# A change to a kernel

A Trainium2 kernel in raw Bass. Each change is traced through the code before it is run; then its result is given, and at the end why.

## The inputs

From the reference program:

~~~python
D_MODEL = 1024
BATCH = 1
SEQ = 256
DEPTH = 2
HEAD_DIM = 64
EPS = 1e-6
N_BRANCH = 3
CONV_WIDTH = D_MODEL
CONV_KERNEL = 31
RET_HEADS = 4
RET_QK_DIM = D_MODEL // RET_HEADS
RET_V_DIM = 2 * RET_QK_DIM
RET_CHUNK = 128
RET_THETA = 10000.0
ATTN_HEADS = D_MODEL // HEAD_DIM
ATTN_KV_HEADS = 4
ATTN_WINDOW = 128
ATTN_BLOCK = 128
ROPE_THETA = 500000.0
ROPE_DIM = HEAD_DIM // 4
IN_SPLITS = (
    2 * CONV_WIDTH,
    CONV_WIDTH,
    RET_HEADS * RET_QK_DIM,
    RET_HEADS * RET_QK_DIM,
    RET_HEADS * RET_V_DIM,
    RET_HEADS * RET_V_DIM,
    ATTN_HEADS * HEAD_DIM,
    ATTN_KV_HEADS * HEAD_DIM,
    ATTN_KV_HEADS * HEAD_DIM,
    ATTN_HEADS * HEAD_DIM,
    N_BRANCH * D_MODEL,
)
IN_WIDTH = sum(IN_SPLITS)
D_MIX = D_MODEL
N_Q_HEADS = 8
N_KV_HEADS = 2
GQA_GROUP = N_Q_HEADS // N_KV_HEADS
D_ATTN = N_Q_HEADS * HEAD_DIM
D_KV = N_KV_HEADS * HEAD_DIM
WINDOW = 128
ATT_BLOCK = 128
N_BUCKETS = 32
MAX_DISTANCE = 128
D_CONV = D_MIX // 4
CONV_WIDTH_2 = 3
def setup_inputs(seed=0):
    out = dict(first_inputs(seed))
    for name, value in second_inputs(seed + 1).items():
        if name != "x":
            out[name + "_2"] = value
    return out
def setup_inputs(seed=0):
    import zlib
    import numpy as np
    out = dict(_drawn_inputs(seed))
    spreads = {}
    factors = {'conv_b': 4.766,
     'conv_ln_g': 7.603,
     'conv_ln_b': 8.0,
     'q_norm_g': 8.0,
     'k_norm_g': 8.0,
     'attn_sink': 8.0,
     'norm1_g_2': 6.029,
     'norm2_g_2': 8.0,
     'q_norm_g_2': 8.0,
     'k_norm_g_2': 8.0,
     'attn_sink_2': 22.073,
     'sgu_b_2': 8.0,
     'out_norm_g_2': 6.944}
    for name, (base, spread) in spreads.items():
        noise = np.random.default_rng([zlib.crc32(name.encode()), seed]).standard_normal(out[name].shape)
        drawn = base * np.exp(spread * noise) if base else spread * noise
        out[name] = __import__('jax').numpy.asarray(drawn.astype(out[name].dtype))
    for name, factor in factors.items():
        out[name] = (out[name] * factor).astype(out[name].dtype)
    return out
~~~

## The kernel

This version passes the check below. Parts that the changes do not touch are left out, as marked.

~~~python
import numpy as np
from contextlib import ExitStack
import concourse.bass as bass
from concourse import mybir
F32 = mybir.dt.float32
F32R = mybir.dt.float32r
U32 = mybir.dt.uint32
ACT = mybir.ActivationFunctionType
ALU = mybir.AluOpType
AX = mybir.AxisListType
P = 128
DEPTH = 2
D = 1024
# ... lines 14 to 24 left out
class Plan:
    def __init__(self):
        self.steps, self.units, self.slots = [], 0, 0
    def add(self, name, kind, j=0, units=0, slots=0):
        self.steps.append(dict(name=name, kind=kind, j=j, u=self.units, nu=units, n=self.slots, ns=slots))
# ... lines 30 to 83 left out
            pl.add(name, "A", c, 2, 2)
        pl.add("attn_values", "T", pair, slots=1)
    pl.add("attn_act", "T")
    for c in range(2):
        half_units("w_attn_out", CH * c)
        pl.add("out2", "A", c, 2, 2)
    pl.add("decays", "T")
    def rgate(c):
        half_units("w_in", RG + CH * c)
        pl.add("rgate", "A", c, 2, 2)
    rgate(0)
    pl.add("ret_scores", "T", 0)
    rgate(1)
    pl.add("ret_values", "T", 0, slots=2)
    pl.add("ret_scores", "T", 1)
    rgate(2)
    pl.add("ret_out", "T", 0)
    pl.add("ret_values", "T", 1, slots=2)
    pl.add("ret_scores", "T", 2)
    rgate(3)
    pl.add("ret_out", "T", 1)
    pl.add("ret_values", "T", 2, slots=2)
    pl.add("ret_scores", "T", 3)
    for c in range(2):
        half_units("w_in", GL + 1024 + CH * c)
        pl.add("g1", "A", c, 2, 2)
    pl.add("ret_out", "T", 2)
    pl.add("ret_values", "T", 3, slots=2)
    pl.add("ret_out", "T", 3)
    for c in range(2):
        half_units("w_ret_out", CH * c, (0, 1024))
        pl.add("out1", "A", c, 4, 2)
    pl.add("merge_act", "T")
    for c in range(2):
        half_units("w_out", CH * c)
        pl.add("final", "A", c, 2, 2)
    assert len(src) == pl.units
    return pl, src
PLAN1, SRC1 = plan_first()
U1 = PLAN1.units
class Steps:
    def __init__(self, engine, sem):
        self.engine, self.sem, self.n = engine, sem, 0
    def step(self, ins):
        ins.then_inc(self.sem, 1)
        self.n += 1
        return self.n
    def wait(self, n=None):
        self.engine.wait_ge(self.sem, self.n if n is None else n)
    def link(self, ins):
        self.step(ins)
        self.wait()
def arena(nc, base):
    at = [base]
    def place(name, shape, dtype=F32, offset=None):
        size = 4
        for s in shape[1:]:
            size *= s
        if offset is None:
            offset = at[0]
            at[0] += (size + 31) // 32 * 32
        return nc.alloc_sbuf_tensor_at(name, shape, dtype, offset=offset)
    place.at = at
    return place
def fp32_pieces(w_hi, w_lo, x_hi, x_lo):
    return ((w_hi, x_hi), (w_hi, x_lo), (w_lo, x_hi))
CONSTS = dict(ident=128, cosr=256, sinr=256, mask=512, pos=512, neg=512, cosa=16, sina=16, iota=128, caus=128)
def const_offsets():
    at, out = 0, {}
    for k, n in CONSTS.items():
        out[k] = (at, n)
        at += n
    return out, at
COFF, CN = const_offsets()
P1 = dict(norm_g=8, dw=8 * TAPS, db=8, ln_g=8, ln_b=8, qg=64, kg=64, sink=16, decay=8)
def offsets(table):
    at, out = 0, {}
    for k, n in table.items():
        out[k] = (at, n)
        at += n
# ... lines 164 to 170 stand in the diff
def first_layer(nc, env, l, inp):
    x_dram = env["xd"]
    pb = arena(nc, env["base1"])
    Xr = pb("f_x", [P, NT, D])
    ada, c_row = Xr[:, 0, :], Xr[:, 1, :]
    n1 = COFF["iota"][0]
    CO = pb("f_const", [P, n1])
    PA = pb("f_par", [P, P1N])
    BG = pb("f_bgate", [P, D])
    con = {k: CO[:, a:a + n] for k, (a, n) in COFF.items() if a < n1}
    par = {k: PA[:, a:a + n] for k, (a, n) in P1OFF.items()}
    h_hi, h_lo = env["h_hi"], env["h_lo"]
    NRAW, NW = 2, 3
    raw = pb("f_raw", [P, NRAW, UNIT])
    w_hi = pb("f_whi", [P, NW, UNIT], F32R)
    w_lo = pb("f_wlo", [P, NW, UNIT], F32R)
    a_hi = pb("f_ahi", [P, KT, T], F32R)
    a_lo = pb("f_alo", [P, KT, T], F32R)
    ones = pb("f_ones", [P, P], offset=pb.at[0])
    merged = pb("f_merged", [P, NT, D])
    tg = pb("f_tg", [P, NT, D])
    tmp = pb("f_tmp", [P, 4, CH])
    stat = pb("f_stat", [P, 288 + HALF_MOD])
    minus_half = pb("f_mhalf", [P, 8])
    rt = pb("f_rt", [P, 2, P])
    conv_at = pb.at[0]
    VW = T + 2 * PADC
    vpad = pb("f_vpad", [P, KT, VW])
    cy = pb("f_cy", [P, KT, T])
    cg = pb("f_cg", [P, KT, T])
    rv = pb("f_rv", [P, NT, 2048], offset=conv_at)
    pt = pb("f_pt", [P, 2, CH], offset=conv_at + 16384)
    attn_at = pb.at[0]
    qT = pb("f_qT", [P, KT, T])
    kT = pb("f_kT", [P, 4, T])
    av = pb("f_av", [P, NT, T])
    ag = pb("f_ag", [P, NT, D])
    rg = pb("f_rg", [P, NT, 2048], offset=attn_at)
    rqT = pb("f_rqT", [P, KT, T])
    rkT = pb("f_rkT", [P, KT, T])
    assert pb.at[0] <= nc.sbuf_usable_end, (pb.at[0], nc.sbuf_usable_end)
    dec = pb("f_dec", [P, 2, CH], offset=conv_at + 16384)
    rog = pb("f_rog", [P, NT, CH], offset=conv_at + 20480)
    tmpx = tmp[:, :, :].rearrange("p (t a) n -> p t (a n)", t=NT)
    rtw = rt[:, :, :].rearrange("p a n -> p (a n)")
    tmpx8 = tmp[:, :, :].rearrange("p a (b n) -> p (a b) n", b=2)
    sm = tmp[:, :, :].rearrange("p (t a) n -> p t (a n)", t=2)
    qn = rqT[:, :, :].rearrange("p (t j b) n -> p t j (b n)", t=NT, j=2)
    kd = rkT[:, 0:4, :].rearrange("p (t b) n -> p t (b n)", t=NT)
    SS, RS, ASS, ARS, NMX, SUM, ES, RDEN, MV, RRS, BST, NSINK, MOD = (
        stat[:, a:b] for a, b in ((0, 2), (2, 4), (8, 56), (56, 104), (104, 136), (136, 168), (168, 200), (168, 200),
                                  (200, 216), (216, 224), (224, 272), (272, 288), (288, 288 + HALF_MOD)))
    with ExitStack() as cx:
        psA = cx.enter_context(nc.psum_tensor("f_psA", [P, 4, CH], F32))
        psS = cx.enter_context(nc.psum_tensor("f_psS", [P, 4, CH], F32))
        names = """in_x in_par in_bg raw0 raw1 hi_ready lo_ready unit_done acc_read small_ready small_read
            dve_step pool_step const_ready par_ready x_sq x_rstd x_norm h_hi_ready tanh_ready g_t
            a_sq a_ss a_rstd a_qn act_hi act_lo conv_y conv_sq conv_sd conv_u conv_t conv_p
            s_ready s_masked s_negmax s_exp s_sink pt_ready pt_read o_ready m_add
            decay_exp dec_arg dec_ready ro_ready r_var r_rstd r_og m_done x_done out_x in_crow in_ada ada_done out_mod""".split()
        S = {n: cx.enter_context(nc.semaphore("f_" + n)) for n in names}
        raw_in = [S["raw0"], S["raw1"]]
        steps = PLAN1.steps
        unit_step = {}
        for s in steps:
            for u in range(s["u"], s["u"] + s["nu"]):
                unit_step[u] = s
        by = {(s["name"], s["j"]): s for s in steps}
        small, m = {}, 0
        for name, count in (("norm", 4), ("tq0", 2), ("tq1", 2), ("tk", 2), ("conv", 2)):
            small[name] = m
            m += count
        m_attention = m
        small_after = {}
        for name, count in (("attn_act", 4), ("rs0", 1), ("rs1", 1), ("ro0", 2), ("rs2", 1), ("ro1", 2), ("rs3", 1), ("ro2", 2), ("ro3", 2),
                            ("merge_act", 4)):
            small_after[name] = m
            m += count
        small.update(small_after)
        def done(name, j=0):
            s = by[(name, j)]
            return s["u"] + s["nu"]
        def bias_of(branch):
            return inp["bgate"][bass.ds(l * 3 + branch, 1), :, :].rearrange("o p n -> p (o n)")
        with nc.Block() as block:
            @block.sync
            def _(sp):
                sp.dma_start(Xr[:, :, :], x_dram).then_inc(S["in_x"], 16)
                sp.dma_start(CO[:, :], inp["consts"][:, 0:n1]).then_inc(S["in_par"], 16)
                sp.dma_start(PA[:, :], inp["par1"][bass.ds(l, 1), :, :].rearrange("o p n -> p (o n)")).then_inc(S["in_par"], 16)
                def load(u, k):
                    src = inp["ws1"][bass.ds(l * U1 + u, 1), :, :].rearrange("o p n -> p (o n)")
                    sp.dma_start(raw[:, k, :], src).then_inc(raw_in[k], 16)
                sp.dma_start(BG[:, :], bias_of(0)).then_inc(S["in_bg"], 16)
                for k in range(NRAW):
                    load(k, k)
                for u in range(NRAW, U1):
# ... lines 268 to 274 stand in the diff
                        sp.dma_start(ada, inp["ada"][bass.ds(l * HALF_MOD + a, 1), :, :].rearrange("o p n -> p (o n)")).then_inc(S["in_ada"], 16)
                    sp.wait_ge(S["lo_ready"], u + 1 - NRAW)
                    load(u, u % NRAW)
                sp.wait_ge(S["ada_done"], HALF_MOD)
                sp.dma_start(inp["mod_cols"][bass.ds(l, 1), :, :].rearrange("o p n -> p (o n)"), MOD).then_inc(S["out_mod"], 16)
                sp.dma_start(Xr[:, :, :], x_dram).then_inc(S["in_x"], 16)
                sp.wait_ge(S["out_mod"], 16)
                sp.wait_ge(S["x_done"], 4)
                sp.dma_start(x_dram, Xr[:, :, :]).then_inc(S["out_x"], 16)
                sp.wait_ge(S["out_x"], 16)
            @block.tensor
            def _(pe):
                ident = con["ident"]
                pe.wait_ge(S["in_par"], 32)
                def small_bank(i):
                    if i >= 4:
                        pe.wait_ge(S["small_read"], i - 3)
                    return psS[:, i % 4, :]
                def transposes(first, src, waits=None):
                    for b in range(4):
                        bank = small_bank(first + b)
                        if waits:
                            waits(b)
                        for kk in range(2):
                            for t in range(NT):
                                c = 2 * b + kk
                                last = nc.tensor.transpose(bank[:, kk * T + t * P:kk * T + (t + 1) * P],
                                                           src[:, t, c * P:(c + 1) * P], ident)
                        last.then_inc(S["small_ready"], 1)
                pe.wait_ge(S["x_norm"], 2)
                transposes(small["norm"], tmpx)
                pe.wait_ge(S["small_read"], small["norm"] + 4)
                for s in steps:
                    name, kind, j, n = s["name"], s["kind"], s["j"], s["n"]
                    if s["ns"] and n + s["ns"] > 4 and kind != "T":
                        pe.wait_ge(S["acc_read"], n + s["ns"] - 4)
                    if kind == "B":
                        u = s["u"]
                        pe.wait_ge(S["lo_ready"], u + 1)
                        wh, wl = w_hi[:, u % NW, :], w_lo[:, u % NW, :]
                        for f in range(2):
                            for kt in range(KT):
                                c = kt * 256 + f * P
                                for i, (w, x) in enumerate(fp32_pieces(wh, wl, h_hi, h_lo)):
                                    last = nc.tensor.matmul(psA[:, n % 4, f * T:(f + 1) * T], w[:, c:c + P], x[:, kt, :],
                                                            start=kt == 0 and i == 0, stop=kt == KT - 1 and i == 2)
                        last.then_inc(S["unit_done"], 1)
                    elif kind == "A":
                        if name == "out0":
                            pe.wait_ge(S["act_lo"], 1)
                        elif name == "out2":
                            pe.wait_ge(S["small_read"], small["attn_act"] + 4)
                        elif name == "out1":
                            pe.wait_ge(S["small_read"], small["ro3"] + 2)
                        elif name == "final":
                            pe.wait_ge(S["small_read"], small["merge_act"] + 4)
                        own = name in ("out0", "out2", "final")
                        for v in range(s["nu"]):
                            u = s["u"] + v
                            pe.wait_ge(S["lo_ready"], u + 1)
                            wh, wl = w_hi[:, u % NW, :], w_lo[:, u % NW, :]
                            xh, xl = (a_hi, a_lo) if own or (name == "out1" and v < 2) else (h_hi, h_lo)
                            for t in range(NT):
                                for k in range(4):
                                    kt = (4 * v + k) % KT
                                    ts_ = slice(t * P, (t + 1) * P)
                                    for i, (x, w) in enumerate(fp32_pieces(xh, xl, wh, wl)):
                                        last = nc.tensor.matmul(psA[:, (n + t) % 4, :], x[:, kt, ts_],
                                                                w[:, k * CH:(k + 1) * CH],
                                                                start=v == 0 and k == 0 and i == 0,
                                                                stop=v == s["nu"] - 1 and k == 3 and i == 2)
                            last.then_inc(S["unit_done"], 1)
                    elif name == "tq":
                        for b in range(2):
                            bank = small_bank(small[f"tq{j}"] + b)
                            pe.wait_ge(S["a_qn"], NT * (j + 1))
                            for kk in range(2):
                                for t in range(NT):
                                    c = 2 * b + kk
                                    last = nc.tensor.transpose(bank[:, kk * T + t * P:kk * T + (t + 1) * P],
# ... lines 355 to 449 left out
            def _(act):
# ... lines 451 to 470 left out
                for t in range(NT):
                    nc.scalar.activation(tg[:, t, :], Xr[:, t, :], ACT.Square, accum_out=SS[:, t:t + 1]).then_inc(S["x_sq"], 1)
# ... lines 473 to 480 left out
                for s in steps:
                    name, j, n = s["name"], s["j"], s["n"]
                    if s["nu"]:
                        heads(s["u"] + s["nu"] + 1)
                        if name in ("glu_b", "cgate", "agate", "rgate", "aq", "akv"):
                            act.wait_ge(S["unit_done"], s["u"] + s["nu"])
# ... lines 487 to 510 left out
                        nc.scalar.activation(tmpx8, cy[:, :, :], ACT.Square).then_inc(S["conv_sq"], 1)
                    elif name == "conv_scale":
                        act.wait_ge(S["small_read"], small["conv"] + 2)
                        nc.scalar.activation(rtw, rtw, ACT.Sqrt).then_inc(S["conv_sd"], 1)
                        act.wait_ge(S["conv_u"], 1)
                        nc.scalar.activation(tmpx8, cy[:, :, :], ACT.Tanh, scale=0.5).then_inc(S["conv_t"], 1)
                        act.wait_ge(S["conv_p"], 1)
                        nc.scalar.activation(a_hi[:, :, :], cy[:, :, :], ACT.Copy, scale=0.25).then_inc(S["act_hi"], 1)
                    elif name in ("tq", "tk"):
                        m = small[f"tq{j}" if name == "tq" else "tk"]
                        dst = qT if name == "tq" else kT
                        for b in range(2):
                            act.wait_ge(S["small_read"], m + b)
                            act.wait_ge(S["small_ready"], m + b + 1)
                            k = (4 * j if name == "tq" else 0) + 2 * b
                            nc.scalar.activation(dst[:, k:k + 2, :].rearrange("p a n -> p (a n)"), psS[:, (m + b) % 4, :], ACT.Copy).then_inc(S["small_read"], 1)
                    elif name == "rv":
                        act.wait_ge(S["unit_done"], s["u"] + s["nu"])
                        act.wait_ge(S["act_lo"], 1)
                        for t in range(NT):
                            act.wait_ge(S["acc_read"], n + t)
                            nc.scalar.activation(rv[:, t, j * CH:(j + 1) * CH], psA[:, (n + t) % 4, :], ACT.Copy).then_inc(S["acc_read"], 1)
                    elif name == "attn_start":
                        def exps(p):
                            act.wait_ge(S["s_negmax"], p + 1)
                            for i in range(4):
                                row = sm[:, p % 2, i * T:(i + 1) * T]
                                c = 4 * p + i
                                ins = nc.scalar.activation(row, row, ACT.Exp, bias=NMX[:, c:c + 1], accum_out=SUM[:, c:c + 1])
                            ins.then_inc(S["s_exp"], 1)
                            for hh in range(2):
                                c = 4 * p + 2 * hh
                                ins = nc.scalar.activation(ES[:, c:c + 2], NMX[:, c:c + 2], ACT.Exp,
                                                           bias=par["sink"][:, 2 * p + hh:2 * p + hh + 1])
                            ins.then_inc(S["s_sink"], 1)
                        exps(0)
                    elif name == "attn_probs":
                        act.wait_ge(S["pt_ready"], j + 1)
                        if j:
                            act.wait_ge(S["o_ready"], j)
                        for hh in range(2):
                            nc.scalar.activation(pt[:, hh, :], psS[:, 2 + hh, :], ACT.Copy).then_inc(S["pt_read"], 1)
                        if j < 7:
                            exps(j + 1)
                    elif name == "attn_act":
                        cast_heads(small["attn_act"], a_hi, 4)
                    elif name == "merge_act":
                        cast_heads(small["merge_act"], a_hi, 4)
                    elif name == "decays":
                        def decay(h):
                            act.wait_ge(S["dec_arg"], h + 1)
                            nc.scalar.activation(dec[:, h % 2, :], dec[:, h % 2, :], ACT.Exp).then_inc(S["dec_ready"], 1)
                        decay(0)
                        decay(1)
                    elif name == "ret_values" and j < 2:
                        decay(j + 2)
                    elif name == "ret_out":
                        cast_heads(small[f"ro{j}"], (a_hi if j < 2 else h_hi)[:, 4 * (j % 2):4 * (j % 2) + 4, :], 2)
            @block.gpsimd
            def _(pool):
                own = Steps(pool, S["pool_step"])
                def rstd(dst, src, width, scale, done):
                    own.link(nc.gpsimd.tensor_scalar(dst, src, scale, EPS, ALU.mult, ALU.add))
                    nc.gpsimd.tensor_tensor(dst, dst, minus_half[:, 0:width], ALU.pow).then_inc(done, 1)
                own.step(nc.gpsimd.memset(minus_half[:, :], -0.5))
                nc.gpsimd.memset(ones[:, :], 1.0 / D).then_inc(S["const_ready"], 1)
                nc.gpsimd.memset(vpad[:, :, 0:PADC], 0.0).then_inc(S["const_ready"], 1)
                nc.gpsimd.memset(vpad[:, :, PADC + T:VW], 0.0).then_inc(S["const_ready"], 1)
                own.wait()
                pool.wait_ge(S["x_sq"], NT)
                rstd(RS, SS, NT, 1.0 / D, S["x_rstd"])
                for i in range(6):
                    pool.wait_ge(S["a_ss"], i + 1)
                    w = 8 if i < 4 else 4
                    rstd(ARS[:, 8 * i:8 * i + w], ASS[:, 8 * i:8 * i + w], w, 1.0 / 64, S["a_rstd"])
                for h in range(4):
                    pool.wait_ge(S["r_var"], h + 1)
                    rstd(RRS[:, 2 * h:2 * h + 2], MV[:, 4 * h:4 * h + 4].rearrange("p (t k) -> p t k", k=2)[:, :, 1], 2, 1.0, S["r_rstd"])
            @block.vector
            def _(dve):
                own = Steps(dve, S["dve_step"])
                V = nc.vector
                converted = [0]
                def rests(upto):
                    while converted[0] <= min(upto, U1 - 1):
                        u = converted[0]
                        dve.wait_ge(S["hi_ready"], u + 1)
                        V.tensor_tensor(w_lo[:, u % NW, :], raw[:, u % NRAW, :], w_hi[:, u % NW, :].bitcast(F32),
                                        ALU.subtract).then_inc(S["lo_ready"], 1)
                        converted[0] += 1
                casts = [1]
                def cast_rests(first, dst_hi, dst_lo, banks):
                    for b in range(banks):
                        casts[0] += 1
                        dve.wait_ge(S["act_hi"], casts[0])
                        V.scalar_tensor_tensor(dst_lo[:, 2 * b:2 * b + 2, :].rearrange("p a n -> p (a n)"), psS[:, (first + b) % 4, :], 0.5,
                                               dst_hi[:, 2 * b:2 * b + 2, :].rearrange("p a n -> p (a n)").bitcast(F32),
                                               ALU.mult, ALU.subtract).then_inc(S["small_read"], 1)
                dve.wait_ge(S["in_par"], 32)
                own.step(V.tensor_scalar(par["dw"], par["dw"], 0.5, None, ALU.mult))
                own.step(V.tensor_scalar(par["qg"], par["qg"], 0.125, None, ALU.mult))
                own.step(V.tensor_scalar(NSINK, par["sink"], -1.0, None, ALU.mult))
                dve.wait_ge(S["decay_exp"], 1)
                own.step(V.tensor_scalar(par["decay"], par["decay"], -1.0, None, ALU.mult))
                dve.wait_ge(S["x_rstd"], 1)
                dve.wait_ge(S["in_x"], 16)
                for t in range(NT):
                    V.tensor_scalar(tmpx[:, t, :], Xr[:, t, :], RS[:, t:t + 1], None, ALU.mult).then_inc(S["x_norm"], 1)
                rests(0)
                for kt in range(KT):
                    dve.wait_ge(S["h_hi_ready"], kt - kt % 2 + 2)
                    ins = V.scalar_tensor_tensor(h_lo[:, kt, :], psS[:, (small["norm"] + kt // 2) % 4, (kt % 2) * T:(kt % 2 + 1) * T],
                                                 par["norm_g"][:, kt:kt + 1], h_hi[:, kt, :].bitcast(F32), ALU.mult, ALU.subtract)
                    ins.then_inc(S["small_read"], 1) if kt % 2 else own.step(ins)
                taps_total = KT * TAPS
                tap_done = {}
                tap_next = [0]
                def taps(upto):
                    for i in range(tap_next[0], min(upto, taps_total)):
                        pair, r = divmod(i, 2 * TAPS)
                        k, f = divmod(r, 2)
                        ft = 2 * pair + f
                        w = par["dw"][:, ft * TAPS + k:ft * TAPS + k + 1]
                        v = vpad[:, ft, k:k + T]
                        if k == 0:
                            if f == 0:
                                dve.wait_ge(S["const_ready"], 3)
                                dve.wait_ge(S["acc_read"], by[("glu_a", pair)]["n"] + 1)
                            ins = V.tensor_scalar(cy[:, ft, :], v, w, par["db"][:, ft:ft + 1], ALU.mult, ALU.add)
                        else:
                            own.wait(tap_done[i - 2])
                            ins = V.scalar_tensor_tensor(cy[:, ft, :], v, w, cy[:, ft, :], ALU.mult, ALU.add)
                        if i == taps_total - 1:
                            ins.then_inc(S["conv_y"], 1)
                        else:
                            tap_done[i] = own.step(ins)
                    tap_next[0] = max(tap_next[0], min(upto, taps_total))
                u_tap0, u_tap1 = by[("glu_b", 1)]["u"], by[("conv_mean", 0)]["u"]
                bc8 = lambda ap: ap.rearrange("p (o n) -> p o n", o=1).to_broadcast([P, KT, T])
                def rotate_heads(x, t, heads_):
                    cos = con["cosa"][:, 8 * t:8 * t + 8].rearrange("p (a b n) -> p a b n", a=1, b=1).to_broadcast([P, heads_, 2, 8])
                    sin = con["sina"][:, 8 * t:8 * t + 8].rearrange("p (a b n) -> p a b n", a=1, b=1).to_broadcast([P, heads_, 2, 8])
                    xs = x[:, :, 0:16].rearrange("p h (b n) -> p h b n", b=2)
                    w = heads_ * 16
                    m1 = rt[:, 0, 0:w].rearrange("p (h b n) -> p h b n", h=heads_, b=2)
                    m2 = rt[:, 1, 0:w].rearrange("p (h b n) -> p h b n", h=heads_, b=2)
                    own.step(V.tensor_tensor(m1, xs, cos, ALU.mult))
                    own.link(V.tensor_tensor(m2, xs, sin, ALU.mult))
                    own.step(V.tensor_tensor(xs[:, :, 0, :], m1[:, :, 0, :], m2[:, :, 1, :], ALU.subtract))
                    return V.tensor_tensor(xs[:, :, 1, :], m1[:, :, 1, :], m2[:, :, 0, :], ALU.add)
                def modulations(u):
                    a = ada_tile(u)
                    if a is not None:
                        if a == 0:
                            dve.wait_ge(S["in_crow"], 16)
                        dve.wait_ge(S["in_ada"], 16 * (a + 1))
                        V.scalar_tensor_tensor(ada, ada, 1.0, c_row, ALU.mult, ALU.mult, accum_out=MOD[:, a:a + 1]).then_inc(S["ada_done"], 1)
                asq, aqn, gts, bgs = 0, 0, 0, 0
                for s in steps:
                    name, j, n = s["name"], s["j"], s["n"]
                    if s["nu"]:
                        rests(s["u"] + s["nu"] + 1)
                        for u in range(s["u"], s["u"] + s["nu"]):
                            modulations(u)
                        dve.wait_ge(S["unit_done"], s["u"] + s["nu"])
                    A = [psA[:, (n + t) % 4, :] for t in range(NT)]
                    if name == "glu_a":
                        dve.wait_ge(S["tanh_ready"], tanh_at[n - 1] + 1)
                        for f in range(2):
                            V.scalar_tensor_tensor(vpad[:, 2 * j + f, PADC:PADC + T], tmp[:, tanh_at[n - 1] % 4, f * T:(f + 1) * T], 1.0,
                                                   A[0][:, f * T:(f + 1) * T], ALU.add, ALU.mult).then_inc(S["acc_read"], 1)
                    elif name == "cgate":
                        dve.wait_ge(S["tanh_ready"], tanh_at[n] + 1)
                        V.scalar_tensor_tensor(cg[:, 2 * j:2 * j + 2, :].rearrange("p a n -> p (a n)"), tmp[:, tanh_at[n] % 4, :], 1.0,
                                               A[0], ALU.add, ALU.mult).then_inc(S["acc_read"], 1)
                    elif name in ("agate", "rgate"):
                        dst = ag if name == "agate" else rg
                        for t in range(NT):
                            q = tanh_at[n + t]
                            dve.wait_ge(S["tanh_ready"], q + 1)
                            V.scalar_tensor_tensor(dst[:, t, j * CH:(j + 1) * CH], tmp[:, q % 4, :], 1.0, A[t],
                                                   ALU.add, ALU.mult).then_inc(S["acc_read"], 1)
                    elif name in ("aq", "akv"):
                        nh = 8 if name == "aq" else 4
                        for t in range(NT):
                            dve.wait_ge(S["a_sq"], asq + 1)
                            sq = tg[:, (asq % 4) // 2, (asq % 2) * CH:(asq % 2) * CH + nh * 64].rearrange("p (h n) -> p h n", n=64)
                            V.tensor_reduce(ASS[:, 8 * asq:8 * asq + nh], sq, AX.X, ALU.add).then_inc(S["a_ss"], 1)
                            asq += 1
                        for t in range(NT):
                            i = asq - NT + t
                            gain = (par["qg"] if nh == 8 else par["kg"]).rearrange("p (h n) -> p h n", h=1).to_broadcast([P, nh, 64])
                            if nh == 8:
                                x = qn[:, t, j, :].rearrange("p (h n) -> p h n", n=64)
                            else:
                                kx = kd[:, t, :].rearrange("p (h c n) -> p h c n", c=2, n=64)
                                x = kx[:, :, 0, :]
                                own.step(V.tensor_copy(av[:, t, :], A[t][:, 256:512]))
                            dve.wait_ge(S["a_rstd"], i + 1)
                            r = ARS[:, 8 * i:8 * i + nh].rearrange("p (h n) -> p h n", n=1).to_broadcast([P, nh, 64])
                            V.tensor_tensor(x, A[t][:, 0:nh * 64].rearrange("p (h n) -> p h n", n=64), r, ALU.mult).then_inc(S["acc_read"], 1)
                            dve.wait_ge(S["acc_read"], n + t + 1)
                            own.link(V.tensor_tensor(x, x, gain, ALU.mult))
                            ins = rotate_heads(x, t, nh)
                            if nh == 8:
                                ins.then_inc(S["a_qn"], 1)
                            else:
                                own.link(ins)
                                V.tensor_copy(kx[:, :, 1, :], x).then_inc(S["a_qn"], 1)
                    elif name in ("rq", "rk"):
                        dst = rqT if name == "rq" else rkT
                        cos = con["cosr"].rearrange("p (a n) -> p a n", a=1).to_broadcast([P, 2, T])
                        sin = con["sinr"].rearrange("p (a n) -> p a n", a=1).to_broadcast([P, 2, T])
                        x = A[0].rearrange("p (a n) -> p a n", a=2)
                        i = 0 if name == "rq" else 1
                        m1 = tg[:, i, 0:CH].rearrange("p (a n) -> p a n", a=2)
                        m2 = tg[:, i, CH:D].rearrange("p (a n) -> p a n", a=2)
                        own.step(V.tensor_tensor(m1, x, cos, ALU.mult))
                        V.tensor_tensor(m2, x, sin, ALU.mult).then_inc(S["acc_read"], 1)
                        dve.wait_ge(S["acc_read"], n + 1)
                        if (name, j) == ("rq", 0):
                            dve.wait_ge(S["small_ready"], small["tk"] + 2)
                        own.step(V.tensor_tensor(dst[:, 2 * j, :], m1[:, 0, :], m2[:, 1, :], ALU.subtract))
                        own.step(V.tensor_tensor(dst[:, 2 * j + 1, :], m1[:, 1, :], m2[:, 0, :], ALU.add))
                    elif name in ("g0", "g1", "g2"):
                        if j == 0:
                            bgs += 1
                            dve.wait_ge(S["in_bg"], 16 * bgs)
                            own.wait()
                        for t in range(NT):
                            V.tensor_tensor(tg[:, t, j * CH:(j + 1) * CH], A[t], BG[:, j * CH:(j + 1) * CH], ALU.add).then_inc(S["acc_read"], 1)
                    elif name in ("out0", "out1", "out2"):
                        for t in range(NT):
                            g = tg[:, t, j * CH:(j + 1) * CH]
                            m = merged[:, t, j * CH:(j + 1) * CH]
                            dve.wait_ge(S["g_t"], {"out0": 4, "out2": 8, "out1": 12}[name])
                            if name == "out0":
                                V.scalar_tensor_tensor(m, g, 1.0, A[t], ALU.add, ALU.mult).then_inc(S["acc_read"], 1)
                                continue
                            w = tmp[:, 2 + t, :]
                            V.scalar_tensor_tensor(w, g, 1.0, A[t], ALU.add, ALU.mult).then_inc(S["acc_read"], 1)
                            dve.wait_ge(S["acc_read"], n + t + 1)
                            V.tensor_tensor(m, m, w, ALU.add).then_inc(S["m_add" if name == "out2" else "m_done"], 1)
                    elif name == "conv_mean":
                        taps(taps_total)
                    elif name == "conv_centre":
                        dve.wait_ge(S["conv_y"], 1)
# ... lines 758 to 853 left out
                    if s["nu"] and u_tap0 <= s["u"] < u_tap1:
                        known = 2 * TAPS * (j + 1 if name == "glu_a" else j if name == "glu_b" else 4)
                        taps(min(known, taps_total * (s["u"] + s["nu"] - u_tap0) // (u_tap1 - u_tap0)))
# ... lines 857 to 896 left out
MODS = 48
def prepare(nc, env, inp):
# ... lines 899 to 906 left out
    with ExitStack() as cx:
        psb = cx.enter_context(nc.psum_tensor("p_psb", [P, H2, CH], F32))
        names = "in_c in_rel x_copied c_tanh_ready c_sum c_ready neg_row bias_mm bias_rows bias_out c_out".split()
        S = {n: cx.enter_context(nc.semaphore("p_" + n)) for n in names}
        with nc.Block() as block:
# ... lines 912 to 918 left out
            def _(act):
# ... lines 920 to 925 left out
                act.dma_start(inp["c_row"], c_act[:, :]).then_inc(S["c_out"], 16)
# ... lines 927 to 949 left out
def second_mixer(nc, env, l, inp):
# ... lines 951 to 997 left out
    with ExitStack() as cx:
# ... lines 999 to 1005 left out
        S = {n: cx.enter_context(nc.semaphore("s_" + n)) for n in names}
# ... lines 1007 to 1015 left out
        with nc.Block() as block:
# ... lines 1017 to 1161 left out
            def _(act):
# ... lines 1163 to 1177 left out
                for t in range(NT):
                    nc.scalar.activation(g1[:, :], Xr[:, t, :], ACT.Square, accum_out=SS[:, t:t + 1]).then_inc(S["x_sq"], 1)
# ... lines 1180 to 1184 left out
                for s in steps:
                    name, j, n = s["name"], s["j"], s["n"]
                    if s["nu"]:
                        heads(s["u"] + s["nu"] + 1)
                    if name in ("q", "kvsu"):
                        act.wait_ge(S["unit_done"], s["u"] + s["nu"])
# ... lines 1191 to 1194 left out
                    elif name == "mix":
# ... lines 1196 to 1201 left out
                        def exps(p):
                            act.wait_ge(S["s_negmax"], p + 1)
                            for t in range(NT):
                                for hh in range(2):
                                    row = sm[:, p % 2, hh * 384:hh * 384 + P] if t == 0 else sm[:, p % 2, hh * 384 + P:hh * 384 + 384]
                                    c = 4 * p + 2 * t + hh
                                    ins = nc.scalar.activation(row, row, ACT.Exp, bias=NMX[:, c:c + 1], accum_out=SUM[:, c:c + 1])
# ... lines 1209 to 1226 left out
                        for t in range(NT):
                            nc.scalar.activation(tmp[:, 2 + t, 0:256], ys[:, t, :], ACT.Square, accum_out=YSS[:, 2 + t:3 + t]).then_inc(S["y_sq"], 1)
                        act.wait_ge(S["acc_read"], n_heads + 4)
                        for t in range(NT):
                            nc.scalar.activation(tmp[:, t, :], ya[:, t, :], ACT.Square, accum_out=YSS[:, t:t + 1]).then_inc(S["y_sq"], 1)
# ... lines 1232 to 1237 left out
                    elif name == "norm2":
                        act.wait_ge(S["x_done"], 4)
                        for t in range(NT):
                            nc.scalar.activation(g1[:, :], Xr[:, t, :], ACT.Square, accum_out=SS2[:, t:t + 1]).then_inc(S["x_sq"], 1)
# ... lines 1242 to 1269 left out
            def _(dve):
# ... lines 1271 to 1314 left out
                for s in steps:
                    name, j, n = s["name"], s["j"], s["n"]
                    if s["nu"]:
                        rests(s["u"] + s["nu"] + 1)
                        dve.wait_ge(S["unit_done"], s["u"] + s["nu"])
# ... lines 1320 to 1472 left out
def peer(nc, env, l, inp):
# ... lines 1474 to 1495 left out
    c_row = pb("e_crow", [P, D], offset=B_at)
    ada = [pb("e_ada0", [P, D], offset=B_at + 4096), pb("e_ada1", [P, D], offset=hot_at + 6144)]
# ... lines 1498 to 1518 left out
    with ExitStack() as cx:
        ps = cx.enter_context(nc.psum_tensor("e_ps", [P, 8, CH], F32))
        names = """in_const in_keys raw0 raw1 raw2 in_x out_x hi_ready lo_pool lo_dve unit_done psd_read score_mm sc_copied
            dve_step t_sub t_exp iv_ready picks_mm picks_copied hot1_ready hot2_ready hot1_act dist_ready neg_ready w_mm w_read_dve w_read_act
            staged_mult weighted g_hi_ready g_lo_ready gate_mm gate_ready prod_done x_done in_crow in_ada ada_done out_mod""".split()
        S = {n: cx.enter_context(nc.semaphore("e_" + n)) for n in names}
# ... lines 1525 to 1534 left out
        with nc.Block() as block:
            @block.sync
            def _(sp):
# ... lines 1538 to 1551 left out
                for i in range(RING, NU):
                    if i == ADA_UNIT:
                        sp.wait_ge(S["staged_mult"], 1)
                        sp.dma_start(c_row[:, :], inp["c_row"]).then_inc(S["in_crow"], 16)
                    a = next_mod(i)
                    if a is not None:
                        if a >= 2:
                            sp.wait_ge(S["ada_done"], a - 1)
                        sp.dma_start(ada[a % 2][:, :], inp["ada"][MODS + a, :, :]).then_inc(S["in_ada"], 16)
# ... lines 1561 to 1564 left out
                sp.wait_ge(S["ada_done"], MODS)
# ... lines 1566 to 1578 left out
            def _(pe):
# ... lines 1580 to 1637 left out
                for g in range(GROUPS):
                    gates(g)
                    n = staged_after(g)
                    if n is not None:
# ... lines 1642 to 1653 left out
            def _(act):
# ... lines 1655 to 1717 left out
                for g in range(GROUPS):
# ... lines 1719 to 1722 left out
                    if n is not None:
# ... lines 1724 to 1744 left out
            def _(dve):
# ... lines 1746 to 1814 left out
                def modulation(i):
                    a = next_mod(i)
                    if a is not None:
                        if a == 0:
                            dve.wait_ge(S["in_crow"], 16)
                        dve.wait_ge(S["in_ada"], 16 * (a + 1))
                        V.scalar_tensor_tensor(ada[a % 2][:, :], ada[a % 2][:, :], 1.0, c_row[:, :], ALU.mult, ALU.mult,
                                               accum_out=modn[:, a:a + 1]).then_inc(S["ada_done"], 1)
# ... lines 1823 to 1846 left out
                for g in range(GROUPS):
# ... lines 1848 to 1851 left out
                    if n is not None:
# ... lines 1853 to 1855 left out
                for g in range(GROUPS - 4, GROUPS):
                    n = staged_after(g)
                    if n is not None:
# ... lines 1859 to 1864 left out
                for n in range(first, ND):
                    weigh(n)
                    rest(n + RING)
                    modulation(n - 2)
# ... lines 1869 to 1871 left out
                for x in range(NE):
# ... lines 1873 to 1875 left out
                    modulation(ND + x - 2)
# ... lines 1877 to 1941 left out
def second_arrays(c_2, rel_bias_2, w_ada_2, b_ada_2, norm1_g_2, norm2_g_2, w_in_2, q_norm_g_2, k_norm_g_2, attn_sink_2,
# ... lines 1943 to 1947 left out
    ada = np.empty((DEPTH * MODS, P, D), f)
    par = np.empty((DEPTH, P, P2N), f)
    for l in range(DEPTH):
        for u, (w, r0, c0, layout) in enumerate(SRC2):
            ws2[l * U2 + u] = unit_array(weights[w][l], r0, c0, layout)
        ada[l * MODS:(l + 1) * MODS] = w_ada_2[l].T.reshape(MODS, P, D)
# ... lines 1954 to 1967 left out
    return dict(c=np.tile(c_2[0], (P, 1)),
                rel=rel_bias_2, pick=pick, ada=ada, par2=par, ws2=ws2,
# ... lines 1970 to 1975 left out
def kernel(x, norm_g, w_in, b_gate, conv_dw, conv_b, conv_ln_g, conv_ln_b, ret_decay, q_norm_g, k_norm_g, attn_sink,
# ... lines 1977 to 1988 left out
    inp = {name: nc.dram_tensor(name, a.shape, mybir.dt.from_np(a.dtype), kind="ExternalInput").ap() for name, a in arrays.items()}
    inp["bias_rows"] = nc.dram_tensor("bias_rows", (P, H2, BIAS_N), F32, kind="Internal").ap()
    inp["c_row"] = nc.dram_tensor("c_row", (P, D), F32, kind="Internal").ap()
    inp["mod_cols"] = nc.dram_tensor("mod_cols", (2 * DEPTH, P, HALF_MOD), F32, kind="Internal").ap()
    inp["out"] = nc.dram_tensor("out", (P, NT, D), F32, kind="ExternalOutput").ap()
# ... lines 1994 to 1996 left out
~~~

## The check

Each version is built for the chip and then run in the instruction-level simulator with its race detector on. The run must end, and the outputs must be finite and agree with the reference within bounds. A version can fail by a data race, a semaphore race, a deadlock, NaN or inf, wrong values, a read of memory that it has not written, or a refusal by the build. The simulator fills memory that was never written with NaN and refuses most reads of bytes that still belong to an earlier tile. The race detector takes semaphore waits and drains, with what follows from them, as order. Queue order serves between TensorE's matmuls and transposes, except in the row-tile case below; on another engine it does not order a compute instruction's write after an earlier compute instruction's read, whatever the distance. It also counts as data races, when nothing orders them, two engines on one PSUM bank and 32-partition quadrant, reads included; two matmuls from different row tiles of one tiling mode into one bank and quadrant; and two Pool instructions in which different Q7 cores both read or both write the same 16 partitions, the cores being counted from each operand's start partition. A wait on an engine's compute instruction covers its earlier compute instructions. Most reads of SBUF or PSUM bytes last written under another tensor's name are refused, padding included.

## Change 1, to the kernel above

~~~diff
--- before.py
+++ after.py
@@ -164,7 +164,7 @@
     return out, at
 P1OFF, P1N = offsets(P1)
 HALF_MOD = 24
-ADA_FROM = 4
+ADA_FROM = 28
 def ada_tile(u):
     a, r = divmod(u - ADA_FROM, 2)
     return a if r == 0 and 0 <= a < HALF_MOD else None
@@ -268,7 +268,7 @@
                     if u == ADA_FROM:
                         sp.wait_ge(S["x_norm"], NT)
                         sp.dma_start(c_row, inp["c_row"]).then_inc(S["in_crow"], 16)
-                    a = ada_tile(u - 4)
+                    a = ada_tile(u - 2)
                     if a is not None:
                         if a:
                             sp.wait_ge(S["ada_done"], a)
~~~

### Trace

1. The hunks.
 - `ADA_FROM` goes from 4 to 28. `ada_tile(u)` then names tiles 0..23 at u = 28, 30, ..., 74 instead of 4..50. It moves the `c_row` load, the DVE `modulations` and the accumulated columns of `MOD`.
 - In the sync loop, `ada_tile(u - 4)` becomes `ada_tile(u - 2)`. Tile a is loaded at iteration 30 + 2a (before: 8 + 2a), behind `ada_done` >= a, into `ada = Xr[:, 0, :]`, raising `in_ada`.

2. Does every tile still get loaded? U1 follows from the widths. IN_SPLITS sums to 14848 columns. One unit holds 2048 values per partition: 256 columns at full depth (B), or 512 at half depth (A). That gives 58 units for `w_in`. `w_attn_out` and `w_out` take 4 each, `w_ret_out` takes 8, and the 1024-wide conv output 4, so 78 in all. Tile 23 loads at iteration 76, inside `range(NRAW, U1)`. The count holds.

3. Is `c_row` safe? It is issued at u = 28 after `x_norm` >= 2, the last DVE read of Xr before the reload. The ACT squares come earlier through `x_sq`, then `x_rstd`. DVE waits `in_crow` 16 at a = 0, and sync issues it two iterations before tile 0. This closes.

4. Is the single `ada` buffer protected? Tile a waits `ada_done` >= a, and the increment sits on the instruction that reads and rewrites `ada`. DVE waits `in_ada` 16(a+1), with only one such DMA in flight. There is no race here.

5. The order of the two loops is next. At iteration u, sync waits `ada_done` first, then `lo_ready` >= u - 1, then issues `load(u)`. So load(30 + 2a) stands behind modulations(26 + 2a): load(v), v even, needs the modulation of unit v - 4. DVE runs `rests(s["u"] + s["nu"] + 1)` before any `modulations(u)` of the step, and rests waits `hi_ready` for each of those units, which needs their loads.

6. First trips. For a step of one unit at 28, rests goes to 30. Load 30 needs `ada_done` >= 0 (no wait), tile 0 is issued, and modulations(28) runs. For a two-unit step at 28, rests goes to 31; load 31 needs no tile beyond 0. A two-unit step at 27 reaches 30 only. All progress.

7. Middle trip, two units from 40: rests goes to 42 + 1 = 43. Load 42 needs the modulation of unit 38, in an earlier step. With nu = 2 the highest required modulation is unit s.u - 1 or lower, so it always lies behind. Steps of one or two units are live.

8. What about nu = 4? `pl.add("out1", "A", c, 4, 2)` has it. Counting back from 78, `final` covers 74..77, out1 c = 1 covers 70..73, and out1 c = 0 covers 66..69. Formerly the last tile unit was 50, before these steps; now 66, 68, 70, 72 and 74 carry tiles.

9. Run out1 c = 0. DVE enters with `modulations` done through unit 65: tiles 0..18 (units 28..64), `ada_done` = 19. It calls rests(66 + 4 + 1 = 71). Sync at iteration 68: a = (68 - 2 - 28)/2 = 19, `ada_done` >= 19 is met, tile 19 is issued, then load 68. Iteration 69 has no tile and loads 69. Iteration 70: a = 20, so it waits `ada_done` >= 20. The twentieth increment comes from modulations(66), after rests(71) in DVE program order.

10. DVE converts 66..69, then waits `hi_ready` >= 71 for unit 70. That cast needs `raw` of unit 70, whose load(70) sits after sync's blocked wait. Does anything else raise `ada_done`? `modulations` is the only printed source, and it is called after `rests`. Could PE help? PE can finish units 66..69 from `lo_ready` 70, but it raises neither semaphore. The cycle is closed: sync waits for DVE, DVE for the cast, and the cast for sync.

11. The hidden ACT helper `heads` cannot break this, since no load of unit 70 exists to cast. The late `x_dram` reload and `out_mod` come after all tiles and are never reached. The buffers keep their shapes, so there is no space or operand question.

12. Ranking: no race, unwritten read or build refusal came up on the way. The stop at out1's first step is met on every schedule, in the first call of `first_layer`. The forecast is a hang.

Verdict before the run: it deadlocks (chance of passing: 4 in 100).

### Result

The version deadlocked.

~~~text
DeadlockException: Deadlock detected!
simulate(): machine quiescent with 44 timeline(s) still parked — deadlock:
  core 0 I-19478: parked on SemWait { wait: SyncWait { sync_type: semaphore, id: 165, ant_name: Some("f_ada_done"), wait_mode: sem_ge_imm, wait_value: Some(20), wait_reg: None }, receive_overhead_ns: 0 }
  core 0 I-3686: parked on SemWait { wait: SyncWait { sync_type: semaphore, id: 117, ant_name: Some("f_lo_ready"), wait_mode: sem_ge_imm, wait_value: Some(71), wait_reg: None }, receive_overhead_ns: 29 }
~~~

## Trying a fix

Steps 9 and 10 found this cycle: `ada_done` 20 is sync's wait before load 70, and `lo_ready` 71 fits PE's wait for unit 70. The repair tried here is to run `modulations(66)` before DVE requires unit 70; calling `rests(u + 2)` per unit does so and keeps the final conversion target.

~~~diff
--- before.py
+++ after.py
@@ -670,6 +670,6 @@
                     name, j, n = s["name"], s["j"], s["n"]
                     if s["nu"]:
-                        rests(s["u"] + s["nu"] + 1)
                         for u in range(s["u"], s["u"] + s["nu"]):
+                            rests(u + 2)
                             modulations(u)
                         dve.wait_ge(S["unit_done"], s["u"] + s["nu"])
~~~

For even u, load u + 2 needs the modulation of u - 2, already done; for odd u, that of u - 3. Tile u is issued before load u + 2, so both DVE waits can end. Tile 23 arrives at iteration 76. Counts and buffers stay unchanged. The remaining risk is a left-out wait on the reloaded `Xr` before `modulations(74)`, which is unlikely because the residual belongs to `final`. Chance of passing: 90 in 100.

The patched version passed the check.

The run confirms that the patch cures the cycle (the patched version was not run on a chip). Both changed lines stay. In DVE's order, later conversions of a step now stand behind earlier units' tiles. Moving the modulation loop ahead of `rests` would also do by the printed waits, untested: `modulations(68)` needs `lo_ready` 68, which `rests(67)` supplies. The forecast's remark on a left-out wait on `Xr` was a guess. The body of `heads` is left out too, so that its casts arrive in time for `rests(u + 2)` rests on the run.

## Why change 1 failed

The rule comes from the code: program order within each queue plus these semaphores. A load may wait only for a modulation that DVE reaches without needing that load. The kernel before the change had tile units 4 to 50, before any four-unit step, and `ada_tile(u - 4)`, which made load v depend on the modulation of unit v - 6 rather than v - 4. A chip would hang too (not run); the Trainium skill, in Debugging Trainium Hangs, names unsatisfiable semaphore waits as a cause.

The trace in hindsight. The forecast of a hang was right, and by the real cause; steps 9 and 10 decided it.

One detail is false. Step 10, "DVE converts 66..69": the preceding g1 step covers units 64 and 65 and had already run `rests(67)`, so this call converts only 68 and 69. The cycle is unaffected.

The other recounted numbers hold: 14848 columns, 58 units, 78 in all, tile 23 at iteration 76, 19 tiles through unit 64. The unit positions of out1 were derived from a tail of the plan that is printed. The result settles the doubt about `heads`: it did not break the cycle. The patched version passes with `heads` untouched.

To carry over. When a side stream of loads is moved along a prefetch loop, compare its wait distance with the consumer's largest step plus look-ahead: here the v - 4 dependence survives two-unit steps but not a four-unit step that prefetches before it modulates.
